# A change to a kernel

A Trainium2 kernel in Tile. Each change is traced through the code before it is run; then its result is given, and at the end why.

## The inputs

From the reference program:

~~~python
D_MODEL = 1024
BATCH = 1
SEQ = 2048
DEPTH = 1
CONV_WIDTH = D_MODEL
CONV_K = 3
N_Q_HEADS = 16
N_KV_HEADS = 4
HEAD_DIM = 64
ATTN_WIDTH = N_Q_HEADS * HEAD_DIM
KV_WIDTH = N_KV_HEADS * HEAD_DIM
WINDOW = 128
BLOCK = 128
N_BRANCHES = 2
EPS = 1e-6
NEG_INF = -1e30
IN_SIZES = (CONV_WIDTH, CONV_WIDTH, CONV_WIDTH, CONV_WIDTH,
            ATTN_WIDTH, KV_WIDTH, KV_WIDTH, ATTN_WIDTH,
            N_BRANCHES * D_MODEL)
IN_COLS = sum(IN_SIZES)
SPLIT_POINTS = tuple(int(c) for c in np.cumsum(IN_SIZES)[:-1])
kernel_name = "hybrid_shortconv_swa_sink_gated_block"
_drawn_inputs = setup_inputs
def setup_inputs(seed: int = 0) -> dict:
    key = jax.random.key(seed)
    ks = jax.random.split(key, 12)
    f32 = jnp.float32
    x = jax.random.normal(ks[0], (BATCH, SEQ, D_MODEL), f32)
    norm_g = 1.0 + 0.05 * jax.random.normal(ks[1], (DEPTH, D_MODEL), f32)
    w_in = jax.random.normal(ks[2], (DEPTH, D_MODEL, IN_COLS), f32) * D_MODEL ** -0.5
    conv_w = jax.random.normal(ks[3], (DEPTH, CONV_K, CONV_WIDTH), f32) * CONV_K ** -0.5
    q_norm_g = 1.0 + 0.05 * jax.random.normal(ks[4], (DEPTH, HEAD_DIM), f32)
    k_norm_g = 1.0 + 0.05 * jax.random.normal(ks[5], (DEPTH, HEAD_DIM), f32)
    sinks = 0.5 * jax.random.normal(ks[6], (DEPTH, N_Q_HEADS), f32)
    w_conv_out = jax.random.normal(ks[7], (DEPTH, CONV_WIDTH, D_MODEL), f32) * CONV_WIDTH ** -0.5
    w_attn_out = jax.random.normal(ks[8], (DEPTH, ATTN_WIDTH, D_MODEL), f32) * ATTN_WIDTH ** -0.5
    gate_b = 0.02 * jax.random.normal(ks[9], (DEPTH, N_BRANCHES * D_MODEL), f32)
    w_out = jax.random.normal(ks[10], (DEPTH, D_MODEL, D_MODEL), f32) * D_MODEL ** -0.5
    return {"x": x, "norm_g": norm_g, "w_in": w_in, "conv_w": conv_w,
            "q_norm_g": q_norm_g, "k_norm_g": k_norm_g, "sinks": sinks,
            "w_conv_out": w_conv_out, "w_attn_out": w_attn_out,
            "gate_b": gate_b, "w_out": w_out}
def setup_inputs(seed=0):
    import zlib
    import numpy as np
    out = dict(_drawn_inputs(seed))
    spreads = {}
    factors = {'q_norm_g': 8.0, 'k_norm_g': 8.0, 'sinks': 200.0, 'gate_b': 8.0}
    for name, (base, spread) in spreads.items():
        noise = np.random.default_rng([zlib.crc32(name.encode()), seed]).standard_normal(out[name].shape)
        drawn = base * np.exp(spread * noise) if base else spread * noise
        out[name] = __import__('jax').numpy.asarray(drawn.astype(out[name].dtype))
    for name, factor in factors.items():
        out[name] = (out[name] * factor).astype(out[name].dtype)
    return out
~~~

## The kernel

This version passes the check below. Parts that the changes do not touch are left out, as marked.

~~~python
from contextlib import ExitStack
import concourse.bass as bass
import concourse.tile as tile
from concourse import mybir
from concourse.masks import make_identity
from concourse._compat import with_exitstack
F32 = mybir.dt.float32
F32R = mybir.dt.float32r
I32 = mybir.dt.int32
AF = mybir.ActivationFunctionType
ALU = mybir.AluOpType
AX = mybir.AxisListType
P = 128
D = 1024
KC = D // P
T = 1024
H = 512
HB = H // P
NB = T // P
NH = 16
NKV = 4
G = NH // NKV
HD = 64
UC = 256
KP = KC // 2
EPS = 1e-6
NEG = -1e30
RSQRT_MAGIC = 0x5F3759DF
WARM = 10
Q_TWO = 0
WOVEN = 4
KV_BIG, W_FROM = 2, 8
W_LOADS = 0
KV_ORDER = 0
N_TAP, N_B = 3 * KC, 2 * KC
C_B, C_Q, C_K = N_TAP, N_TAP + N_B, N_TAP + N_B + 1
C_G = C_K + 1
C_S = C_G + KC
NC = C_S + NKV * 4
NC_WIDE = 96
COL_V, COL_B, COL_C, COL_Z = 0, 1024, 2048, 3072
COL_Q, COL_K, COL_VV, COL_ZA = 4096, 5120, 5376, 5632
COL_GA, COL_GB = 6656, 7680
COLS = {"q": COL_Q, "k": COL_K, "v": COL_VV, "b": COL_B, "ga": COL_GA, "gb": COL_GB, "z": COL_Z, "za": COL_ZA}
LH, UH = slice(0, HD), slice(HD, P)
QUADS = [slice(32 * k, 32 * k + 32) for k in range(4)]
TURN_WAIT = 3
V_, F_, B_, X_, L_, O_, S_ = 4, 2, 4, 9, 10, 13, 15
HALVES = (LH, UH)
FORMS = (1, 8, 5, 6, 2, 7, 3, 4)
# ... lines 51 to 65 stand in the diff
    "z1 z2 z3 za0 za1 za2+za3 ya0+ya1 ya2+ya3 yb0+yb1 yb2+yb3")
SEQ1 = (
    "ga0+ga1 k q0 v q1 q2 cv0 q3 cv1 cv2 b0 cv3 ga3 b1 cv4 cv5 cv6 b2 cv7 gb1 b3 gb3 ga2 gb0 "
    "gb2 z0 z1 z2 z3 za0 za1 za2+za3 ya0+ya1 ya2+ya3 yb0+yb1 yb2+yb3")
STATS_AT = 115
ORDER = (1, 5, 6, 2, 7, 3, 4)
PAIR_PIECES = ((0, 0), (0, 1), (1, 0), (1, 1), (0, 2), (1, 2), (0, 3), (1, 3))
SUM_AT = {5: 0, 6: 1, 7: 2, 4: 3}
RAW_AT = {1: (0, 0), 2: (1, 0), 3: (1, 1)}
SET_AHEAD = 3
Z_AHEAD = 2
Y_AHEAD = 4
SET_STEP = 3
H_AT = (3, 15, 28, 80)
W_AT = [18, 30, 67, 84]
ADD_WAIT = 2
K_LOAD = 4
K_WAIT = 10
H_UP = 3
SUM_WAIT = 6
AT0 = [
    51, 56, 62, 66, 72, 78, 82, 87, 93, 99, 103, 108, 113, 119, 123, 127, 130, 135, 139, 142, 146, 149,
    153, 156, 160, 164, 167, 170, 174, 177, 181, 184]
AT1 = [
    41, 48, 56, 61, 67, 72, 75, 81, 84, 87, 90, 96, 99, 105, 109, 115, 119, 123, 126, 129, 132, 138,
    141, 144, 147, 150, 154, 157, 161, 164, 168, 174]
EVAC = {(0, 0): 3, (1, 1): 4, (0, 1): 5, (1, 0): 6}
@with_exitstack
def block_kernel(
    ctx: ExitStack,
    tc: tile.TileContext,
    x: bass.AP,
    xt: bass.AP,
    consts_in: bass.AP,
    wkv: bass.AP,
    w_in: bass.AP,
    w_conv_out: bass.AP,
    w_attn_out: bass.AP,
    w_out: bass.AP,
    out: bass.AP,
):
    nc = tc.nc
    S = x.shape[1]
    NT = S // T
    x2, out2, xt2, w_in2 = x[0], out[0], xt, w_in
    w_co, w_ao, w_o = w_conv_out, w_attn_out, w_out[0]
    consts = ctx.enter_context(tc.tile_pool(name="consts", bufs=1))
    oppool = ctx.enter_context(tc.tile_pool(name="oppool", bufs=28))
    wpool = ctx.enter_context(tc.tile_pool(name="wpool", bufs=8))
    rawpool = ctx.enter_context(tc.tile_pool(name="rawpool", bufs=4))
    big = ctx.enter_context(tc.tile_pool(name="big", bufs=19))
    upool = ctx.enter_context(tc.tile_pool(name="upool", bufs=2))
    small = ctx.enter_context(tc.tile_pool(name="small", bufs=12))
    ps_x = ctx.enter_context(tc.tile_pool(name="ps_x", bufs=2, space=bass.MemoryType.PSUM))
    ps_y = ctx.enter_context(tc.tile_pool(name="ps_y", bufs=1, space=bass.MemoryType.PSUM))
    ps_s = ctx.enter_context(tc.tile_pool(name="ps_s", bufs=1, space=bass.MemoryType.PSUM))
    ps_m = ctx.enter_context(tc.tile_pool(name="ps_m", bufs=3, space=bass.MemoryType.PSUM))
    dram = ctx.enter_context(tc.tile_pool(name="dram", bufs=1, space=bass.MemoryType.DRAM))
    def slot(shape, dt, name):
        return big.tile(shape, dt, tag="big", name=name)
    def optile(name, shape=(P, 2, H), dt=F32R):
        return oppool.tile(list(shape), dt, tag="op", name=name)
    def x_bank(name):
        return ps_x.tile([P, H], F32, tag="x", name=name)
    def mbank(name):
        return ps_m.tile([P, HB, P], F32, tag="m", name=name)
    ET = mybir.EngineType
    ctx.enter_context(tc.manual_schedule(
        engines={ET.PE, ET.Activation, ET.DVE, ET.Pool, ET.SP}))
    q2d = [[dram.tile([P, 2 * NB, 2, 2, HD], F32, name=f"q2d{t}_{j}") for j in range(NKV)]
           for t in range(NT)]
    kd = [dram.tile([NKV, P, 2, T], F32, name=f"kd{t}") for t in range(NT)]
    vd = dram.tile([NKV, HD, S // HD + 2, P], F32, name="vd")
    rkd = [None] + [dram.tile([NKV, 2 * NB, HD], F32, name=f"rkd{t}") for t in range(1, NT)]
    od = [dram.tile([KC, P, T], F32, name=f"od{t}") for t in range(NT)]
    ocd = [dram.tile([KC, P, T], F32, name=f"ocd{t}") for t in range(NT)]
    ycd = [dram.tile([KC, P, T], F32, name=f"ycd{t}") for t in range(NT)]
    hd = [None] + [dram.tile([KC, P, T], F32, name=f"hd{t}") for t in range(1, NT)]
    sd = {}
    for key in [(k, t) for t in range(NT) for k in "hca"][1:] + [("w", 0)]:
        sd[key] = dram.tile([4, KP, P, H], F32, name="sd" + "_".join(str(i) for i in key))
    yd = [dram.tile([KC, P, T], F32, name=f"yd{t}") for t in range(NT)]
    md = [dram.tile([KC, P, T], F32, name=f"md{t}") for t in range(NT)]
# ... lines 149 to 155 stand in the diff
    nc.vector.memset(zf, 0.0)
    seen = small.tile([P, 1], F32, tag="sx", bufs=3, name="seen")
    nc.scalar.activation(out=seen, in_=zf[:, 0:1], func=AF.Sqrt)
    ident = consts.tile([P, P], F32, name="ident")
    make_identity(nc, ident)
    ones = slot([P, P], F32, "ones")
    nc.gpsimd.memset(ones, 1.0)
    mask_f = slot([P, 2, HD], F32, "mask_f")
    for h in range(2):
        nc.gpsimd.affine_select(
            out=mask_f[:, h, :], in_=ones[:, 0:HD], pattern=[[1, HD]], compare_op=ALU.is_gt,
            fill=0.0, base=h * HD, channel_multiplier=-1)
    mask_i = consts.tile([P, HD], I32, name="mask_i")
    for h in range(2):
        nc.gpsimd.tensor_copy(mask_i[HALVES[h]], mask_f[HALVES[h], h, :])
    negc = consts.tile([P, HD], F32, name="negc")
    nc.gpsimd.memset(negc, NEG)
    sink_r = cols[:, C_S:NC].rearrange("p (j h c) -> p j h c", h=2, c=2)
    nsink_r = consts.tile([P, NKV, 2, 2], F32, name="nsink_r")
    gqk = consts.tile([P, 1], F32, name="gqk")
    hbias = consts.tile([P, 2 * KC], F32, name="hbias")
    def zero_prev():
# ... lines 178 to 183 stand in the diff
        nc.vector.tensor_scalar(
            out=hbias, in0=cols[:, C_B:C_Q], scalar1=0.5, scalar2=None, op0=ALU.mult)
        nc.vector.tensor_scalar(
            out=nsink_r, in0=sink_r, scalar1=-1.0, scalar2=None, op0=ALU.mult)
    def tap(i, c):
        return cols[:, i * KC + c : i * KC + c + 1]
    halo = consts.tile([P, KC, 2], F32, name="halo")
    class Woven:
        def __init__(self):
            self.steps, self.inside = [], False
        def one(self):
            if self.steps and not self.inside:
                self.inside = True
                self.steps.pop(0)()
                self.inside = False
        def chain(self, *steps):
            left = list(steps)
            def step():
                left.pop(0)()
            self.steps.extend([step] * len(steps))
            def upto():
                while left:
                    self.one()
            return upto
        def some(self, n):
            for _ in range(n):
                self.one()
        def __getattr__(self, name):
            f = getattr(nc.vector, name)
            def g(*args, **kw):
                r = f(*args, **kw)
                self.one()
                return r
            return g
    vec = Woven()
    def rsqrt(a, n, name, src, scale, then, root=False):
        r = small.tile([P, n], F32, tag="sm", name=f"{name}_r")
        t = small.tile([P, n], F32, tag="sm", name=f"{name}_t")
        ts, stt = nc.vector.tensor_scalar, nc.vector.scalar_tensor_tensor
        first = lambda: ts(out=a, in0=src, scalar1=scale, scalar2=EPS, op0=ALU.mult, op1=ALU.add)
# ... lines 224 to 228 left out
        else:
            steps = [
# ... lines 231 to 233 left out
                lambda: ts(out=r.bitcast(I32), in0=t.bitcast(I32), scalar1=-1, scalar2=RSQRT_MAGIC,
                           op0=ALU.mult, op1=ALU.add)]
        for _ in range(1 if root else 3):
            steps += [
                lambda: nc.vector.tensor_tensor(out=t, in0=r, in1=r, op=ALU.mult),
                lambda: stt(out=t, in0=t, scalar=-0.5, in1=a, op0=ALU.mult, op1=ALU.mult),
                lambda: stt(out=r, in0=t, scalar=1.5, in1=r, op0=ALU.add, op1=ALU.mult)]
        return vec.chain(*steps, lambda: then(r))
    def split(hi, lo, src):
        nc.scalar.copy(hi, src)
        return vec.tensor_tensor(out=lo, in0=src, in1=hi.bitcast(F32), op=ALU.subtract)
    def add(o, a, b, eng=None):
        return (eng or vec).tensor_tensor(out=o, in0=a, in1=b, op=ALU.add)
    def sub(o, a, b, eng=None):
        return (eng or vec).tensor_tensor(out=o, in0=a, in1=b, op=ALU.subtract)
    def mul(o, a, b, eng=None):
        return (eng or vec).tensor_tensor(out=o, in0=a, in1=b, op=ALU.mult)
# ... lines 251 to 254 left out
    def load_half(i=None):
        if i is None:
# ... lines 257 to 260 left out
        if kind == "R":
            raw = rawpool.tile([P, 2, H], F32, tag="raw", name=name)
            for p in range(2):
                nc.sync.dma_start(raw[:, p], srcs[(2 * h + p) * P : (2 * h + p + 1) * P])
                for c in FIRST_X.get((i, p), ()):
                    xt_load(c, 0)
        else:
            raw = rawpool.tile([P, 2, KP, P], F32, tag="raw", name=name)
            w, c0 = srcs[h]
            if key[0] == "o":
                src = w[:, :, c0 : c0 + P].rearrange("(j p) r c -> r p j c", p=2)
                for p in range(2):
                    nc.sync.dma_start(raw[:, p], src[:, p])
            else:
                nc.sync.dma_start(raw, w[c0 // P].rearrange("r (p j c) -> r p j c", p=2, c=P))
        raws[i] = raw
# ... lines 277 to 283 left out
    def pieces_of(n):
# ... lines 285 to 287 left out
        def two(hi, lo, src):
            return (lambda: nc.scalar.copy(hi, src),
                    lambda: vec.tensor_tensor(
                        out=lo, in0=src, in1=hi.bitcast(F32), op=ALU.subtract))
        if kind == "R":
            return w, []
        if kind:
# ... lines 295 to 301 left out
            def single():
                if n in paired:
                    hl = [slot([P, KP, P], F32R, f"{name}_d{i}") for i in "hl"]
# ... lines 305 to 309 left out
            def sums():
                ra, rb = raws[2 * n], raws[2 * n + 1]
                def f():
                    sub(ra[:, 0], ra[:, 0], rb[:, 0])
                    summed.append(vec.chain(
                        lambda: add(rb[:, 0], rb[:, 0], rb[:, 1]),
                        lambda: sub(rb[:, 1], rb[:, 1], ra[:, 0]),
                        lambda: sub(ra[:, 1], ra[:, 1], rb[:, 1])))
# ... lines 318 to 357 left out
    def force(n, m):
        while m not in ready[n]:
            ab = piece()
            assert ab is not None, (plan[n], m, live)
# ... lines 362 to 374 left out
    def product(ps, u, n, ops, start):
        force(u, n)
        hi, lo = ready[u][n]
        for j in range(KP):
            b = ops[n][j]
# ... lines 380 to 384 left out
        d = done.setdefault(u, set())
        d.add(n)
        live[0] -= sum(c for m, c in USES if n in m and m <= d and not (u in paired and n == 4))
    def spare(name):
        return consts.tile([P, H], F32, tag="s5", bufs=2, name=name)
    def flat_bank(name):
        return mbank(name).rearrange("p b q -> p (b q)")
    def sunit(key, ops, fin, two=False, other=False):
# ... lines 393 to 396 left out
        product(xb, u, 1, ops, True)
# ... lines 398 to 400 left out
        if two:
            product(xb, u, 2, ops, False)
# ... lines 403 to 405 left out
        product(vb, u, 5, ops, True)
# ... lines 407 to 409 left out
        product(Y, u, 6, ops, False)
        add(vb, s5, Y)
        yield
        if not two:
            product(xb, u, 2, ops, False)
            fin(0, 0, xb)
            yield
        product(Y, u, 7, ops, False)
        fin(1, 1, (Y, s5))
        yield
        product(vb, u, 3, ops, False)
        fin(0, 1, vb)
        yield
        product(Y, u, 4, ops, False)
        fin(1, 0, Y)
        yield
    def qunit(key, ops, fin):
        u = unit(key)
        nm = "_".join(str(i) for i in key)
        for q in range(2):
            for i in range(2):
                ps = x_bank(f"Q{nm}_{i}_{q}")
                for p in range(2):
                    force(u, (i, p))
                    hi, lo = ready[u][i, p]
                    for j in range(KP):
                        b = ops[B_AT[p, q]][j]
# ... lines 437 to 444 left out
    def kv_by_token(places, banks):
        for blocks, chunks, last in places:
            for c in chunks:
# ... lines 448 to 452 left out
                for b, k in pairs:
                    if b not in banks:
                        banks[b] = bank_of(b)
                    q, i = divmod(b, HB)
                    x = plain_ops[B_AT[c % 2, q]][c // 2]
                    m, w = terms[k]
                    nc.tensor.matmul(
                        banks[b], lhsT=x[:, m, i * P : (i + 1) * P], rhs=w[c % 2],
                        start=c == 0 and k == 0, stop=c == KC - 1 and k == 2)
                if last and c % 2 and c // 2 < KP - KV_BIG:
                    live[0] -= 2
            yield
    def into(dst, val, vector=False):
        if isinstance(val, tuple):
            add(dst, *val)
        elif vector:
            vec.tensor_copy(dst, val)
        else:
            nc.scalar.copy(dst, val)
    def plain(val, name):
        if isinstance(val, tuple):
            t = slot([P, H], F32, name)
            add(t, *val)
            return t
        return val
    def x_load(t, b, eng):
        xt = optile(f"x{t}_{b}", (P, D), F32)
        r0 = t * T + b * P
        eng.dma_start(xt, x2[r0 : r0 + P, :])
        return xt
    def x_square(xt, ss, i, junk=None):
        nc.scalar.activation(out=xt if junk is None else junk, in_=xt, func=AF.Square, accum_out=ss[:, i : i + 1])
    def x_rsqrt(t, b0, n, ss, dst, root=False):
        ms = small.tile([P, n], F32, tag="sm", name=f"ms{t}_{b0}")
        return rsqrt(ms, n, f"hr{t}_{b0}", ss, 1.0 / D, lambda r: nc.vector.tensor_copy(dst, r), root)
    def x_roots(t, q, rs, pt=None):
        if pt is None:
            pt = mbank(f"ptr{t}_{q}")
        for b in range(HB):
            nc.tensor.transpose(pt[:, b, :], rs[:, b : b + 1].to_broadcast([P, P]), ident)
        rb = slot([P, H], F32, f"rb{t}_{q}")
        nc.scalar.copy(rb, pt.rearrange("p b q -> p (b q)"))
# ... lines 495 to 530 stand in the diff
        op_split(t, m, j, raw[2 * j + src[0], src[1]] if src else st["t4"][j], st["ops"])
    tick = [0]
    at = {}
    def put(n, f):
        at.setdefault(max(n, tick[0] + 1), []).append(f)
    def later(f):
        put(tick[0] + 1, f)
    def run(gen):
        while True:
            tick[0] += 1
            if next(gen, gen) is gen:
                tick[0] -= 1
                return
            hi, lo = (piece() if tick[0] >= W_FROM else None) or (None, None)
            if hi:
                hi()
            fs = at.pop(tick[0], [])
            for f in fs[:3]:
                f()
            if lo:
                lo()
            for f in fs[3:]:
                f()
            ahead_loads()
            vec.some(WOVEN)
    def turn4(src, name):
        pt = mbank(name)
        for b in range(HB):
            nc.tensor.transpose(pt[:, b, :], src[:, b * P : (b + 1) * P], ident)
        return pt
    rtok = consts.tile([P, NB], F32, name="rtok")
    class KV:
        def __init__(self):
            self.banks, self.ss, self.nats = {}, {}, {}
        def squares(self, n):
            q, i = divmod(n, 2)
            if i == 0:
                self.ss[q] = small.tile([P, 4 * HB], F32, tag="ss", bufs=3, name=f"kss0_{q}")
            sq = slot([P, H], F32, f"ksq0_{n}")
            nat = self.nats[n] = slot([P, 2, UC], F32, f"k0_{n}_n")
            for k in range(2):
                b = 2 * n + k
                rooted[q]()
                nc.scalar.activation(
                    out=nat[:, k], in_=self.banks[b][:, 0:UC], func=AF.Copy, scale=rtok[:, b : b + 1])
            nc.scalar.activation(out=sq, in_=nat.rearrange("p k c -> p (k c)"), func=AF.Square)
            put(tick[0] + 1, lambda: vec.tensor_reduce(
                out=self.ss[q][:, i * 8 : (i + 1) * 8], in_=sq.rearrange("p (h d) -> p h d", d=HD),
                axis=AX.X, op=ALU.add))
        def values(self, n):
            rooted[n // 2]()
            for b in (2 * n, 2 * n + 1):
                v = slot([P, NKV, 2, HD], F32R, f"v0_{b}")
                src = self.banks[b][:, UC:].rearrange("p (j d) -> p j d", d=HD)
                r = rtok[:, b : b + 1]
                nc.scalar.activation(out=v[:, :, 0], in_=src, func=AF.Copy, scale=r)
                vec.scalar_tensor_tensor(
                    out=v[:, :, 1], in0=src, scalar=r, in1=v[:, :, 0].bitcast(F32),
                    op0=ALU.mult, op1=ALU.subtract)
# ... lines 590 to 608 left out
    def k_out(t, i, q, src):
        nm = f"k{t}_{i}_{q}"
        hi, lo = slot([P, H], F32R, f"{nm}_h"), slot([P, H], F32R, f"{nm}_l")
        split(hi, lo, src)
# ... lines 613 to 621 left out
    def head_reduce(sq, ss, n):
        vec.tensor_reduce(
            out=ss[:, n * 8 : (n + 1) * 8], in_=sq.rearrange("p (h d) -> p h d", d=HD), axis=AX.X, op=ALU.add)
# ... lines 625 to 628 left out
    def squares_sum(a, name):
# ... lines 630 to 634 left out
        return both, [
            lambda k=k: nc.vector.tensor_tensor(
                out=both[QUADS[k]], in0=av[QUADS[k], k % 2], in1=got[QUADS[k]], op=ALU.add)
            for k in range(4)]
    def fin_q(t, j):
        by_pe = t == 0 and BY_PE[j]
        ss = small.tile([P, 32 if by_pe else 64], F32, tag="ss" if by_pe else "ss4", bufs=3 if by_pe else 2, name=f"qss{t}_{j}")
        left = [4]
        def fin(i, q, val):
            nm = f"q{t}_{j}_{i}_{q}"
            qt = slot([P, H], F32, f"{nm}_t")
            into(qt, val)
            wait = Q_PARTS[j] if t == 0 else 0
            if wait:
                put(tick[0] + wait, lambda: parts(i, q, qt))
            else:
                parts(i, q, qt)
            def sums():
                if by_pe:
                    pt = turn4(qt, f"pt{nm}")
                else:
                    pt = mbank(f"pt{nm}")
                    vec.transpose(out=pt.rearrange("p b q -> p (b q)"), in_=qt)
                sq = head_square(pt, nm)
                put(tick[0] + 1, lambda: reduce(sq))
            def reduce(sq):
                if by_pe:
                    head_reduce(sq, ss, 2 * i + q)
                else:
                    n = 2 * i + q
                    vec.tensor_reduce(
                        out=ss[:, n * 16 : (n + 1) * 16], in_=sq.rearrange("p (h d) -> p h d", d=32),
                        axis=AX.X, op=ALU.add)
                left[0] -= 1
                if left[0] == 0:
                    put(tick[0] + 1, rms)
            put(tick[0] + 1 + (Q_SUMS[j] if t == 0 else TURN_WAIT), sums)
        def parts(i, q, qt):
            nm = f"q{t}_{j}_{i}_{q}"
            hi, lo = slot([P, H], F32R, f"{nm}_h"), slot([P, H], F32R, f"{nm}_l")
            nc.scalar.activation(out=hi, in_=qt, func=AF.Copy, scale=gqk)
            vec.scalar_tensor_tensor(
# ... lines 677 to 683 stand in the diff
            if by_pe:
                head_rms(ss, f"q{t}_{j}", by_query, t == 0 and ROOT[j])
            else:
                both, adds = squares_sum(ss, f"q{t}_{j}")
                vec.chain(*adds)
                head_rms(both, f"q{t}_{j}", by_query, t == 0 and ROOT[j])
        def by_query(r):
            rq = consts.tile([P, 2, HB, 2, 2], F32, tag="rq", bufs=4, name=f"rq{t}_{j}")
            if not by_pe:
                vec.tensor_copy(rq, r.rearrange("p (c q b h) -> p q b h c", c=2, q=2, h=2))
                rqs[t, j] = rq
                return
            rv = r.rearrange("p (c q b e) -> p q b c e", c=2, q=2, e=2)
            for e in range(2):
                for h in range(2):
                    vec.tensor_copy(rq[HALVES[e], :, :, h, :], rv[HALVES[h], :, :, :, e])
            rqs[t, j] = rq
        return fin
    def fin_k(t):
        ss = small.tile([P, 64], F32, tag="ss4", bufs=2, name=f"kss{t}")
        kts = {}
        def fin(i, q, val):
            nm = f"k{t}_{i}_{q}"
            kt = slot([P, H], F32, f"{nm}_t")
            into(kt, val)
            def sums():
                pt = mbank(f"pt{nm}")
                vec.transpose(out=pt.rearrange("p b q -> p (b q)"), in_=kt)
                sq = head_square(pt, nm)
                put(tick[0] + 1, lambda: reduce(sq))
            def reduce(sq):
                kts[i, q] = kt
                n = 2 * i + q
                vec.tensor_reduce(
                    out=ss[:, n * 16 : (n + 1) * 16], in_=sq.rearrange("p (h d) -> p h d", d=32),
                    axis=AX.X, op=ALU.add)
                if len(kts) == 4:
                    put(tick[0] + 1, rms)
            put(tick[0] + 1, sums)
        def rms():
            both, adds = squares_sum(ss, f"k{t}")
            vec.chain(*adds)
            head_rms(both, f"k{t}", kept)
        def kept(r):
            rt = small.tile([P, 32], F32, tag="sm", name=f"k{t}_rt")
            vec.transpose(out=rt, in_=r)
            for a in range(4):
                e, s = divmod(a, 2)
                for i in range(2):
                    to = rkd[t][2 * i + e, :, s * 32 : (s + 1) * 32]
                    nc.gpsimd.dma_start(to, rt[32 * a + 16 * i : 32 * a + 16 * i + 16])
# ... lines 735 to 738 left out
        def load(i, q):
            rb = rows[i, q] = slot([P, H], F32, f"k{t}_{i}_{q}_r")
            for e in range(2):
                src = rkd[t][2 * i + e, q * NB : (q + 1) * NB].rearrange("n x -> (n x)")
                nc.gpsimd.dma_start(rb[HALVES[e]], src.unsqueeze(0).to_broadcast([HD, H]))
# ... lines 744 to 748 left out
    def fin_v(t):
        def fin(i, q, val):
            nm = f"v{t}_{i}_{q}"
            vt = slot([P, H], F32, f"{nm}_t")
            into(vt, val)
            def turn():
                pt = turn4(vt, f"pt{nm}")
                hb = (t * NB + q * HB + 1) * 2
                for e in range(2):
                    v = slot([P, HB, 2, HD], F32R, f"{nm}_{e}")
                    split(v[:, :, 0], v[:, :, 1], pt[:, :, HALVES[e]])
                    for n, half in enumerate(HALVES):
                        to = vd[2 * i + e, :, hb : hb + 2 * HB].rearrange(
                            "k (b n) d -> k b n d", n=2)[:, :, n]
                        nc.gpsimd.dma_start(
                            to, v[half].bitcast(F32).rearrange("p b l d -> p b (l d)"))
            put(tick[0] + 1, turn)
        return fin
    lows = [consts.tile([P, 2, 2 * P], F32R, name=f"lows{i}") for i in range(2)]
    for kz in lows:
        nc.gpsimd.memset(kz.bitcast(F32), 0.0)
    def att_load(t, j, b):
# ... lines 771 to 773 left out
        q2 = slot([P, 2, 2, P], F32R, f"q2_{nm}")
# ... lines 775 to 777 left out
        kq = slot([P, 2, 2 * P], F32R, f"kq_{nm}")
# ... lines 779 to 785 left out
        for kt, k0, to, n in blocks:
            here, there = slice(to * P, (to + n) * P), slice(k0 * P, (k0 + n) * P)
# ... lines 788 to 791 left out
    def att_load_v(t, j, b):
        v2 = slot([P, 4, P], F32R, f"v2_{t}_{j}_{b}")
        hb = (t * NB + b) * 2
        v4 = v2.bitcast(F32).rearrange("p n d -> p (n d)")
        src = vd[j, :, hb : hb + 4].rearrange("k n d -> k (n d)")
# ... lines 797 to 802 left out
    def att_scores(t, j, b, ld):
# ... lines 804 to 808 left out
        for h in range(2):
# ... lines 810 to 813 left out
            for n, (to, w, x_) in enumerate(high + low if h else low + high):
                nc.tensor.matmul(
                    to, lhsT=w, rhs=x_, start=n == 0, stop=n == 2, skip_group_check=h == 1)
        sg = sp.rearrange("p h c k -> p (h c) k")
        m = mask_i.unsqueeze(1).to_broadcast([P, G, HD])
        if first:
            vec.copy_predicated(
                sg[:, :, 2 * HD : 3 * HD], m, negc.unsqueeze(1).to_broadcast([P, G, HD]))
            vec.tensor_copy(sg[:, 0:2, HD : 2 * HD], negc.unsqueeze(1).to_broadcast([P, 2, HD]))
        else:
            vec.copy_predicated(sg[:, :, 2 * HD : 3 * HD], m, sg[:, :, 0:HD])
        st = small.tile([P, 6, G], F32, tag="st", name=f"st{nm}")
        vec.tensor_reduce(out=st[:, 0], in_=sg[:, :, HD : 3 * HD], axis=AX.X, op=ALU.max)
        mul(st[:, 5].rearrange("p (h c) -> p h c", c=2), st[:, 0].rearrange("p (h c) -> p h c", c=2), rv)
        vec.scalar_tensor_tensor(
            out=st[:, 1], in0=st[:, 5], scalar=-1.0, in1=nsink_r[:, j].rearrange("p h c -> p (h c)"),
            op0=ALU.mult, op1=ALU.min)
        add(st[:, 2], sink_r[:, j].rearrange("p h c -> p (h c)"), st[:, 1])
        return sg, st, rv
    def att_exp(t, j, b, got):
        sg, st, rv = got
        nc.scalar.activation(out=st[:, 3], in_=st[:, 2], func=AF.Exp)
        p = slot([P, G, P], F32, f"p{t}_{j}_{b}")
        for i in range(G):
            nc.scalar.activation(
                out=p[:, i, :], in_=sg[:, i, HD : 3 * HD], func=AF.Exp, bias=st[:, 1, i : i + 1],
                scale=rv[:, i // 2, i % 2 : i % 2 + 1], accum_out=st[:, 4, i : i + 1])
        return p, st
    def att_norm(got):
        p, st = got
        add(st[:, 5], st[:, 4], st[:, 3])
        vec.reciprocal(out=st[:, 0], in_=st[:, 5])
        mul(p, p, st[:, 0].unsqueeze(2).to_broadcast([P, G, P]))
        return p
    def att_flip(t, j, b, p):
        nm = f"{t}_{j}_{b}"
        f = slot([P, G * P], F32, f"f{nm}")
        vec.transpose(out=f, in_=p.rearrange("p g (b r) -> p b g r", r=32))
# ... lines 852 to 854 left out
    def att_back(t, j, b, fd):
        x = slot([P, G, P], F32, f"x{t}_{j}_{b}")
        src = fd.rearrange("(a r) (b x) -> b r a x", a=4, b=4)
# ... lines 858 to 860 left out
    def att_turn(t, j, b, pt):
        nm = f"{t}_{j}_{b}"
        xh, xl = slot([P, G, P], F32R, f"xh{nm}"), slot([P, G, P], F32R, f"xl{nm}")
        y = slot([P, G, P], F32R, f"yp{nm}")
# ... lines 865 to 867 left out
    def att_low(got):
        pt, xh, xl, y = got
        vec.tensor_tensor(out=xl, in0=pt, in1=xh.bitcast(F32), op=ALU.subtract)
# ... lines 871 to 893 left out
    def att_out(t, j, b, po):
        pov = po.rearrange("p (h e s c q) -> p h e s c q", h=2, e=2, s=2, c=2)
        o = slot([P, 2, 2, P], F32, f"o{t}_{j}_{b}")
# ... lines 897 to 899 left out
    def att_sum(t, j, b, o):
        to = od[t][2 * j : 2 * j + 2, :, b * P : (b + 1) * P].rearrange(
            "c (e d) q -> d (c e) q", d=HD)
        nc.sync.dma_start(to, o[LH].rearrange("p c e q -> p (c e) q"))
        put(tick[0] + ADD_WAIT, lambda: nc.gpsimd.dma_start(
            to, o[UH].rearrange("p c e q -> p (c e) q"), accum_op=ALU.add))
    def fin_cv(t, k, ys):
# ... lines 907 to 919 left out
        def edge():
            if t == 0:
                vec.memset(u[:, 0:2], 0.0)
# ... lines 923 to 926 left out
            for h in range(2):
                y = ys[k, h] = slot([P, H], F32, f"y{t}_{k}_{h}")
                nc.scalar.activation(out=y, in_=u[:, h * H : h * H + H], func=AF.Copy, scale=tap(0, k))
            put(tick[0] + 1, lambda: taps(0))
            put(tick[0] + 2, lambda: taps(1))
        def taps(h):
            y = ys[k, h]
            for i in (1, 2):
                vec.scalar_tensor_tensor(
                    out=y, in0=u[:, h * H + i : h * H + i + H], scalar=tap(i, k), in1=y,
                    op0=ALU.mult, op1=ALU.add)
# ... lines 938 to 946 left out
    def fin_g(t, w, j):
        def fin(i, q, val):
            k = 2 * j + i
            th = slot([P, H], F32, f"th{t}_{w}_{k}_{q}")
            def act(src):
                nc.scalar.activation(
                    out=th, in_=src, func=AF.Tanh, bias=hbias[:, w * KC + k : w * KC + k + 1], scale=0.5)
                nc.sync.dma_start(gd[t][w][k, :, hs(q)], th)
            if isinstance(val, tuple):
                add(th, *val)
# ... lines 957 to 960 left out
    def sums_of(key, j, r, eng, n0=None):
        def first():
            sub(r[0, 0], r[0, 1], r[0, 0])
            eng.dma_start(sd[key][0, j], r[0, 0])
            sub(r[0, 1], r[1, 1], r[0, 1])
            eng.dma_start(sd[key][2, j], r[0, 1])
        def second():
            sub(r[1, 1], r[1, 1], r[0, 0])
            eng.dma_start(sd[key][1, j], r[1, 1])
            sub(r[1, 0], r[1, 0], r[1, 1])
            eng.dma_start(sd[key][3, j], r[1, 0])
        if n0 is not None:
# ... lines 973 to 980 left out
    def load_set(key, n0, ops):
        nm = "_".join(str(i) for i in key)
        raw = raw_of(key)
        for idx, m in enumerate(ORDER):
            for jj in range(2):
# ... lines 986 to 988 left out
                else:
                    p, q = RAW_AT[m]
                    src = raw[p, js, :, hs(q)]
                got = []
                def ld(m=m, jj=jj, src=src, got=got):
# ... lines 994 to 999 left out
                    else:
                        for i in range(2):
                            got.append(slot([P, H], F32, f"in{nm}_{m}_{jj}_{i}"))
                            nc.sync.dma_start(got[i], src[i])
                def put_in(i, m=m, jj=jj, got=got):
                    o = new_op(nm, m, 2 * jj + i, ops)
                    split(o[:, 0], o[:, 1], got[i])
# ... lines 1007 to 1010 left out
    def fin_z(t, j, src, nm, key, to, at_of, eng):
        got, left = {}, [4]
        second, first = sums_of(key, j, got, eng)
        steps = [lambda: put(tick[0] + 1 + SUM_WAIT, second), lambda: put(tick[0] + 1, first)]
        def load(i, q):
            o = got[i, q] = slot([P, H], F32, f"{nm}in{t}_{j}_{i}_{q}")
# ... lines 1017 to 1019 left out
        def fin(i, q, val):
            k = 2 * j + i
            s = slot([P, H], F32, f"{nm}s{t}_{k}_{q}")
# ... lines 1023 to 1025 left out
            def last():
                o = got[i, q]
                mul(o, o, s)
                if (i, q) != (0, 1):
                    later(lambda: eng.dma_start(to[k, :, hs(q)], o))
# ... lines 1031 to 1033 left out
            if isinstance(val, tuple):
                add(s, *val)
# ... lines 1036 to 1039 left out
    def fin_y(t, w, j, at_of):
        th = {}
        nm = "ya" if w == 0 else "yb"
        def get(i, q):
            k = 2 * j + i
            th[i, q] = slot([P, H], F32, f"th{nm}{t}_{k}_{q}")
            nc.sync.dma_start(th[i, q], gd[t][w][k, :, hs(q)])
        for (i, q), e in EVAC.items():
            put(at_of(e) - Y_AHEAD, lambda i=i, q=q: get(i, q))
        def fin(i, q, val):
# ... lines 1050 to 1052 left out
            vec.scalar_tensor_tensor(
                out=m, in0=m, scalar=1.0, in1=val, op0=ALU.add, op1=ALU.mult)
            if w:
                nc.gpsimd.dma_start(md[t][k, :, hs(q)], m, accum_op=ALU.add)
# ... lines 1057 to 1059 left out
    def fin_o(n):
# ... lines 1061 to 1063 left out
        def get(i, q):
            xr = xrs[i, q] = slot([P, H], F32, f"xr{n}_{i}_{q}")
            nc.sync.dma_start(xr, x2[rows_of(i), hs(q)])
        def fin(i, q, val):
            o = plain(val, f"o{n}_{i}_{q}")
            xr = xrs[i, q]
            vec.scalar_tensor_tensor(
                out=xr, in0=o, scalar=0.5, in1=xr, op0=ALU.mult, op1=ALU.add)
            nc.sync.dma_start(out2[rows_of(i), hs(q)], xr)
        return fin, get
    def w_prep(n0):
        for j in range(KP):
            r = {}
            def ld(j=j, r=r):
                for p in range(2):
                    for q in range(2):
                        r[p, q] = slot([P, H], F32, f"wo_{j}_{p}_{q}")
# ... lines 1081 to 1085 left out
        st = x_state(t)
# ... lines 1087 to 1107 left out
    def h_prep(t, n0):
        st = x_state(t)
        rb = {}
        def roots(q):
            if q == 0:
                rb["banks"] = ps_s.tile([P, 2, HB, P], F32, tag="s", name=f"ptr{t}")
            rb[q] = x_roots(t, q, st["rt"][q], rb["banks"][:, q])
        for q in range(2):
            put(n0 + H_AT[0] + q, lambda q=q: roots(q))
        for j in range(KP):
            r = {}
            def ld(q, j=j, r=r):
# ... lines 1120 to 1124 left out
                for p in range(2):
                    if j >= H_UP:
                        r[p, q] = slot([P, H], F32, f"h{t}_{q}_{2 * j + p}")
# ... lines 1128 to 1130 left out
            def norm(q, j=j, r=r):
                for p in range(2):
                    x_norm(r[p, q], 2 * j + p, rb[q])
# ... lines 1134 to 1145 left out
    NJ = KC // 2
    for t in range(NT):
# ... lines 1148 to 1154 left out
        for word in (SEQ0, SEQ1)[t].split():
            both_ = word.split("+")
            for name in both_:
                if len(both_) > 1:
                    paired.add(len(plan))
# ... lines 1160 to 1165 left out
                elif j is None:
# ... lines 1167 to 1171 left out
    for n in range(S // P // 2):
        t, c0 = divmod(2 * n * P, T)
        if n < 2:
            paired.add(len(plan))
        s(("o", n), (md[t], c0), (md[t], c0 + P))
    state = {}
    def x_state(t):
        return state.setdefault(t, {"raw": {}, "ops": {}, "x": {}, "ss": {}})
    st = x_state(0)
    raw, ops, xs = st["raw"], st["ops"], st["x"]
    xts, plain_ops = {}, {}
    FIRST_X = {(0, 0): (1,), (0, 1): (2, 3), (1, 0): (4,), (1, 1): (5,), (2, 0): (6,), (2, 1): (7,)}
    def xt_load(c, q):
        if c not in xts:
            xts[c] = optile(f"xt{c}", (P, T), F32)
        h = raw[c, q] = xts[c][:, hs(q)]
# ... lines 1188 to 1193 left out
    def plain_op(c, q):
        o = new_op("p", B_AT[c % 2, q], c // 2, plain_ops)
        h = raw[c, q]
        nc.scalar.activation(out=o[:, 0], in_=h, func=AF.Copy, scale=gain(c))
        vec.scalar_tensor_tensor(
            out=o[:, 1], in0=h, scalar=gain(c), in1=o[:, 0].bitcast(F32),
            op0=ALU.mult, op1=ALU.subtract)
    for n in range(2):
        open_prep()
    for n in range(KC // 2):
        u, h = divmod(n, 2)
        if n < KP - KV_BIG:
            live[0] += 2
            w = [[v[:, p * H : (p + 1) * H] for p in range(2)] for v in wpair(f"wkv{n}")]
        else:
            w = [[slot([P, H], F32R, f"wkv{n}_{p}{i}") for p in range(2)] for i in "hl"]
        ready[u][h] = w
        rawlive[0] -= 1
        for p in range(2):
            if n == p == 0:
                vec.tensor_copy(w[0][p], raws[n][:, p])
                plain_op(0, 0)
                sub(w[1][p], raws[n][:, p], w[0][p].bitcast(F32))
            else:
                plain_op(2 * n + p, 0)
                split(w[0][p], w[1][p], raws[n][:, p])
    used[0] = 2
    def first_w(n):
        if n == W_LOADS:
            for _ in range(2):
                load_half()
    def rows(q):
        for b in range(q * HB, (q + 1) * HB):
            xs[b] = x_load(0, b, nc.sync)
    first_w(3)
    rows(0)
    first_w(2)
    for c in range(KC):
        xt_load(c, 1)
    first_w(1)
    rows(1)
    def stats(q, i0):
        if i0 == 0:
            st["ss"][q] = small.tile([P, HB], F32, tag="sx", bufs=3, name=f"ss0_{q}")
        for i in range(i0, i0 + 2):
            x_square(xs[q * HB + i], st["ss"][q], i)
    rooted = {}
    def roots(q):
        rooted[q] = x_rsqrt(0, q * HB, HB, st["ss"][q], rtok[:, q * HB : (q + 1) * HB], True)
    def turned(q):
        rooted[q]()
        if q == 0:
# ... lines 1246 to 1253 stand in the diff
            lambda: stats(1, 0), lambda: stats(1, 2), lambda: roots(1), lambda: turned(1))):
        put(n, f)
    for c in (0, 2, 4, 6, 1, 3, 5, 7):
        put(OP_P[c], lambda c=c: plain_op(c, 1))
    for c in (0, 2, 4, 6, 1, 3, 5, 7):
        put(OP_L[c], lambda c=c: norm_l(0, c, st))
    def forms(i):
        for j in range(KP):
            put(OP_F[KP * i + j], lambda j=j: form(0, FORMS[i], j, st))
    def each(i, f):
        for j in range(KP):
            put(OP_S[KP * i + j], lambda j=j: f(j))
    def rights(p):
        for j in range(KP):
            put(OP_R[2 * j + p], lambda c=2 * j + p: norm_r(0, c, st))
    forms(0)
    rights(0)
    forms(1)
    each(0, lambda j: first_sum(j, st))
    forms(2)
    rights(1)
# ... lines 1275 to 1283 stand in the diff
    kv = KV()
    for n in range(4):
        put(KV_AT["p"][n], lambda n=n: kv.squares(n))
        put(KV_AT["v"][n], lambda n=n: kv.values(n))
    for q in range(2):
        put(KV_AT["r"][q], lambda q=q: kv.rms(q))
    halves = {}
    def bank_of(b):
        if b == 0:
            return Y0
        if b in (2, 3):
            return x_bank(f"kv{b}")
        if b in (1, 4, 5):
            return mbank(f"kv{b}").rearrange("p b q -> p (b q)")
        if b % 2 == 0:
            halves[b] = ps_s.tile([P, 2, H], F32, tag="s", name=f"kv{b}")
        return halves[b - b % 2][:, b % 2]
    first = [(range(HB), (c,), False) for c in range(KC)]
    run(kv_by_token(first, kv.banks))
    zero_prev()
    run(kv_by_token([((4 + 2 * n, 5 + 2 * n), (2 * k, 2 * k + 1), n == 1) for n, k in (
        ((0, 0), (0, 1), (0, 2), (0, 3), (1, 0), (1, 1), (1, 2), (1, 3)),
        ((0, 0), (0, 1), (1, 0), (1, 1), (0, 2), (0, 3), (1, 2), (1, 3)),
        ((0, 0), (1, 0), (0, 1), (1, 1), (0, 2), (1, 2), (0, 3), (1, 3)))[KV_ORDER]], kv.banks))
    def attention(t, places):
        for r, n in enumerate(places):
            j, b = divmod(r, NB)
            got = {}
            def step(k, f, got=got):
                def g():
                    got[k] = f(got)
                return g
            put(n - 5, step("l", lambda g, j=j, b=b: att_load(t, j, b)))
            put(n + V_, step("v", lambda g, j=j, b=b: att_load_v(t, j, b)))
            put(n, step("s", lambda g, j=j, b=b: att_scores(t, j, b, g["l"])))
            put(n + 1, step("e", lambda g, j=j, b=b: att_exp(t, j, b, g["s"])))
            put(n + 2, step("n", lambda g: att_norm(g["e"])))
            put(n + F_, step("f", lambda g, j=j, b=b: att_flip(t, j, b, g["n"])))
            put(n + B_, step("b", lambda g, j=j, b=b: att_back(t, j, b, g["f"])))
            put(n + X_, step("x", lambda g, j=j, b=b: att_turn(t, j, b, g["b"])))
            put(n + L_, step("w", lambda g: att_low(g["x"])))
# ... lines 1325 to 1328 left out
        (ka, oa, fa), (kb, ob, fb) = units
        run(both(sunit(ka, oa, fa), sunit(kb, ob, fb, other=True)))
    tick0 = 0
    for t in range(NT):
        ops = state[t]["ops"]
# ... lines 1334 to 1337 left out
        def unit_of(name, at_of):
            key, j = name.rstrip("0123456789"), int(name[-1]) if name[-1].isdigit() else None
            o = {"ya": opa, "yb": opb}.get(key, ops)
# ... lines 1341 to 1361 left out
        for word in (SEQ0, SEQ1)[t].split():
# ... lines 1363 to 1369 left out
            if word == "yb2+yb3":
                load_set(("h", t + 1) if t + 1 < NT else ("w", 0), n, x_state(t + 1)["ops"])
            names = word.split("+")
# ... lines 1373 to 1375 left out
            elif t == 0 and word == "q0":
                run(qunit(("q", 0, 0), ops, fin_q(0, 0)))
# ... lines 1378 to 1380 left out
    for n, (fin, get) in enumerate(fins):
# ... lines 1382 to 1384 left out
        for k in range(1 + pair_):
            for i, iq in enumerate(((0, 0), (1, 1), (0, 1), (1, 0))):
                put(tick[0] + 1 + i * (1 + pair_), lambda iq=iq, get=fins[n + k][1]: get(*iq))
        if pair_:
            paired_units([(("o", k), state[NT]["ops"], fins[k][0]) for k in range(2)])
        else:
            run(sunit(("o", n), state[NT]["ops"], fin))
    assert not at, sorted(at)
def _layout(np, x, norm_g, w_in, conv_w, q_norm_g, k_norm_g, sinks, w_conv_out, w_attn_out, gate_b,
# ... lines 1394 to 1398 left out
    def branch(a):
        return a.reshape(KP, 2, P, -1, P).transpose(3, 2, 1, 0, 4).reshape(-1, P, KC * P)
    s = sinks.reshape(NKV, 1, 2, 2).transpose(3, 0, 1, 2)
    s = np.broadcast_to(s[:, None], (2, HD, NKV, 2, 2)).reshape(P, NKV * 4)
    cols = [by_chunk(conv_w), by_chunk(gate_b), twice(q_norm_g), twice(k_norm_g), by_chunk(norm_g), s]
    return {"x": x, "xt": x[0].T, "consts": np.concatenate(cols, axis=1),
# ... lines 1405 to 1423 left out
~~~

## The check

Each version is built for the chip and then run in the instruction-level simulator with its race detector on. The run must end, and the outputs must be finite and agree with the reference within bounds. A version can fail by a data race, a semaphore race, a deadlock, NaN or inf, wrong values, a read of memory that it has not written, or a refusal by the build. The simulator fills memory that was never written with NaN and refuses most reads of bytes that still belong to an earlier tile. Tile gives a tile its slot at its first write; tiles of one tag take their slots in the order in which the code first writes them, while other ready work may be reordered; a deadlock over slots is found when the kernel is built.

## Change 1, to the kernel above

~~~diff
--- before.py
+++ after.py
@@ -51,15 +51,16 @@
 Q_PARTS = [1, 4, 4, 0]
 Q_SUMS = [8, 7, 6, 3]
 ROOT = (1, 1, 1, 0)
-BY_PE = [1, 1, 1, 0]
+BY_PE = [1, 1, 0, 0]
 OP_X = [1, 1, 1, 7, 7, 7, 8, 11]
 OP_P = [3, 2, 3, 4, 4, 4, 5, 6]
 OP_L = [7, 8, 7, 7, 8, 7, 9, 7]
 OP_R = [11, 13, 13, 14, 12, 14, 11, 14]
 OP_F = [
-    10, 15, 8, 12, 12, 18, 17, 19, 16, 16, 21, 22, 24, 22, 24, 24, 11, 15, 8, 11, 25, 23, 23, 25, 14,
+    10, 13, 8, 12, 12, 18, 17, 19, 16, 16, 18, 19, 24, 22, 24, 24, 11, 15, 8, 11, 25, 23, 23, 25, 14,
     15, 19, 17, 29, 29, 29, 29]
-OP_S = [15, 16, 16, 19, 21, 17, 23, 23, 20, 19, 22, 22, 27, 21, 23, 28]
+OP_S = [12, 14, 13, 13, 17, 17, 19, 20, 13, 19, 18, 20, 27, 21, 23, 28]
+MINUS = (1, 3, 6, 7)
 OP_K = [11, 12, 18, 22, 8, 13, 20, 32, 15, 31, 26, 28, 39, 36]
 SEQ0 = (
     "q0 q1 q2 q3 cv0 cv1 cv2 cv3 b0 cv4 cv5 b1 b2 cv6 cv7 b3 ga0 gb2 gb1 ga2 gb0 ga1 gb3 ga3 z0 "
@@ -149,7 +150,8 @@
     gd = [[dram.tile([KC, P, T], F32, name=f"gd{t}_{i}") for i in range(2)] for t in range(NT)]
     def hs(q):
         return slice(q * H, (q + 1) * H)
-    cols = consts.tile([P, NC_WIDE], F32, name="cols")[:, 0:NC]
+    wide = consts.tile([P, NC_WIDE], F32, name="cols")
+    cols, ngain = wide[:, 0:NC], wide[:, NC_WIDE - KC :]
     nc.scalar.dma_start(cols, consts_in)
     zero = slot([P, H], F32R, "zero")
     zf = zero.bitcast(F32)
@@ -178,6 +180,8 @@
         for j in range(NKV):
             nc.gpsimd.dma_start(vd[j, :, 0:2].rearrange("k n d -> k (n d)"), zf[LH, 0 : 2 * P])
     def prep_cols():
+        nc.vector.tensor_scalar(
+            out=ngain, in0=cols[:, C_G : C_G + KC], scalar1=-1.0, scalar2=None, op0=ALU.mult)
         nc.vector.tensor_scalar(
             out=gqk, in0=cols[:, C_Q : C_Q + 1], scalar1=cols[:, C_K : C_K + 1],
             scalar2=HD ** -0.5, op0=ALU.mult, op1=ALU.mult)
@@ -495,36 +499,45 @@
         return rb
     def gain(c):
         return cols[:, C_G + c : C_G + c + 1]
-    def x_norm(h, c, rb):
+    def x_norm(h, c, rb, minus=False):
         vec.scalar_tensor_tensor(
-            out=h, in0=h, scalar=gain(c), in1=rb, op0=ALU.mult, op1=ALU.mult)
+            out=h, in0=h, scalar=ngain[:, c : c + 1] if minus else gain(c), in1=rb,
+            op0=ALU.mult, op1=ALU.mult)
     def new_op(nm, m, j, ops):
         o = optile(f"op{nm}_{m}_{j}")
         ops.setdefault(m, {})[j] = o
         return o
     def op_split(t, m, j, src, ops):
         o = new_op(f"h{t}", m, j, ops)
-        split(o[:, 0], o[:, 1], src)
+        if m not in MINUS:
+            split(o[:, 0], o[:, 1], src)
+            return
+        nc.scalar.activation(out=o[:, 0], in_=src, func=AF.Copy, scale=-1.0)
+        vec.scalar_tensor_tensor(
+            out=o[:, 1], in0=src, scalar=-1.0, in1=o[:, 0].bitcast(F32),
+            op0=ALU.mult, op1=ALU.subtract)
     def raw_load(t, q, c, st):
         h = st["raw"][c, q] = slot([P, H], F32, f"h{t}_{q}_{c}")
         nc.gpsimd.dma_start(h, xt2[c * P : (c + 1) * P, t * T + q * H : t * T + (q + 1) * H])
     def norm_l(t, c, st):
-        x_norm(st["raw"][c, 0], c, st["rb"][0])
-    def third(c, st):
-        raw = st["raw"]
-        sub(raw[c - 1, 1], raw[c, 1], raw[c - 1, 1])
+        x_norm(st["raw"][c, 0], c, st["rb"][0], c % 2 == 0)
     def norm_r(t, c, st):
-        x_norm(st["raw"][c, 1], c, st["rb"][1])
+        x_norm(st["raw"][c, 1], c, st["rb"][1], c % 2 == 1)
+    def gather(o, a):
+        nc.gpsimd.dma_start(o, a, accum_op=ALU.add)
     def first_sum(j, st):
         raw = st["raw"]
-        sub(raw[2 * j, 0], raw[2 * j, 1], raw[2 * j, 0])
+        gather(raw[2 * j, 0], raw[2 * j, 1])
     def second_sum(j, st):
         raw = st["raw"]
-        sub(raw[2 * j, 0], raw[2 * j + 1, 1], raw[2 * j, 0])
-    def last_sum(j, st, to=None):
+        gather(raw[2 * j, 0], raw[2 * j + 1, 1])
+    def third(j, st):
         raw = st["raw"]
-        o = st.setdefault("t4", {})[j] = raw[2 * j, 0] if to is None else to
-        sub(o, raw[2 * j + 1, 0], raw[2 * j, 0])
+        gather(raw[2 * j, 1], raw[2 * j + 1, 1])
+    def last_sum(j, st):
+        raw = st["raw"]
+        o = st.setdefault("t4", {})[j] = slot([P, H], F32, f"t4_{j}")
+        add(o, raw[2 * j + 1, 0], raw[2 * j, 0])
     def form(t, m, j, st):
         raw = st["raw"]
         src = {8: (0, 1), 1: (0, 0), 2: (1, 0), 3: (1, 1), 5: (0, 0), 6: (0, 0), 7: (0, 1)}.get(m)
@@ -677,7 +690,7 @@
                 out=lo, in0=qt, scalar=gqk, in1=hi.bitcast(F32), op0=ALU.mult, op1=ALU.subtract)
             for e in range(2):
                 for half, src in ((LH, hi), (UH, lo)):
-                    nc.gpsimd.dma_start(
+                    (nc.sync if t == j == 0 else nc.gpsimd).dma_start(
                         q2d[t][j][half, q * 2 * HB : (q + 1) * 2 * HB, i, e, :],
                         src[HALVES[e]].bitcast(F32).rearrange("p (b x) -> p b x", x=HD))
         def rms():
@@ -1246,8 +1259,6 @@
             rooted["banks"] = ps_s.tile([P, 2, HB, P], F32, tag="s", name="ptr0")
         st.setdefault("rb", {})[q] = x_roots(
             0, q, rtok[:, q * HB : (q + 1) * HB], rooted["banks"][:, q])
-    def t4(j):
-        last_sum(j, st, slot([P, H], F32, f"t4_{j}"))
     put(1, prep_cols)
     for n, f in zip(OP_X, (
             lambda: stats(0, 0), lambda: stats(0, 2), lambda: roots(0), lambda: turned(0),
@@ -1275,9 +1286,9 @@
     each(1, lambda j: second_sum(j, st))
     forms(3)
     forms(4)
-    each(2, lambda j: third(2 * j + 1, st))
+    each(2, lambda j: third(j, st))
     forms(5)
-    each(3, t4)
+    each(3, lambda j: last_sum(j, st))
     forms(6)
     forms(7)
     KV_AT = {"p": OP_K[:4], "v": OP_K[4:8], "r": OP_K[8:10], "b": OP_K[10:]}
~~~

### Trace

1. Hunks in order.
 - `BY_PE[2]` goes 1→0. `OP_F` moves form 1 j=1 (15→13) and form 5 j=2,3 (21,22→18,19). `OP_S` is rewritten for ten of the first twelve sums. `MINUS` is new.
 - The `cols` tile is kept as `wide`, and `ngain` is its last KC=8 columns.
 - `prep_cols` writes `ngain`.
 - `x_norm` gains `minus`. `op_split` negates for forms in `MINUS`. `norm_l` negates even chunks, `norm_r` odd chunks. Three sums become accumulating Pool DMAs inside the `xt` tiles (tag "op"), and `last_sum` allocates `t4_{j}` (tag "big").
 - `fin_q.parts` sends q2d writes for t=j=0 through `nc.sync`.
 - The helper `t4` goes, and the `each` calls follow.

2. `ngain`. C_B=24, C_Q=40, C_K=41, C_G=42, C_S=50, NC=66. The load `nc.scalar.dma_start(cols, consts_in)` fills columns 0..65 and `ngain` is 88..95, so nothing overlaps. The writer is `prep_cols` at `put(1, ...)`, and the first reader is `norm_l` at tick 7. Its source, columns 42..49, comes from that load. Each read `ngain[:, c : c + 1]` is a [P,1] F32 scalar starting at partition 0. This access is written before it is read.

3. Are the signs consistent? Let B00, B10, B01, B11 be the normalised chunk pair by half, the first index being the chunk parity. Now raw00=-B00, raw10=B10, raw01=B01, raw11=-B11.
 - First: raw00 = -B00+B01; the old one was B01-B00. Equal, and form 5 is not in `MINUS`.
 - Second: raw00 = B01-B00-B11; the old one was B11-B01+B00. Negated, and form 6 is in `MINUS`.
 - Third: raw01 = B01-B11; the old one was B11-B01. Negated, and form 7 is in `MINUS`.
 - Last: B10+raw00 = B10-(B11-B01+B00). Equal to the old form 4, not in `MINUS`.
 - Forms 1 and 3 read -B00 and -B11 and are in `MINUS`; 8 and 2 read B01 and B10 and are not.
 The negated split writes hi=-src, then lo=(src·-1)-hi, the same split of -src. The printed `h_prep` calls `x_norm(r[p, q], 2 * j + p, rb[q])` with the default sign, and `load_set` uses `split` directly, so those paths do not see the new signs.

4. Does each sum still fall between the right reads? Equal ticks keep put order: norm_l, forms 0, rights 0, forms 1, first, forms 2, rights 1, second, and so on.
 - j=0: norm_l 7 and 8; form 1 10; norm_r c0 11; first 12; form 8 12; norm_r c1 13, put before third 13; form 3 14; form 5 16; second 17; form 6 24; form 7 25; last 27; form 4 29.
 - j=1: norm_l 7,7; form 1 13; norm_r 13 and 14; first 14, with its source from 13; form 5 16; second 17; form 8 18; third 19; last 21; form 6 22; form 7 23.
 - j=2: norm_l c4 8, put before form 1 at 8; norm_r 12 and 14; first 13; form 8 17; form 5 18; third 18; second 19; form 6 24; form 7 23; last 23.
 - j=3: norm_l 9 and 7; form 1 12; norm_r 11 and 14; first 13; form 8 19; form 5 19; second and third 20; form 6 24; form 7 25; last 28.
 Form 2 reads raw10 at 11, 15, 8, 11, after its norm; form 3 at 14, 15, 19, 17 follows norm_r. `OP_P` ends at 6, so the plain reads precede normalisation. No value is taken from the wrong stage.

5. Are the accumulating DMAs ordered? The Trainium skill's DMA page warns that an accumulate reads its destination and writes later, and that queue order does not order two DMAs. For j=0, `gather(raw[0, 0], raw[0, 1])` reads columns 512..1023 of `xt0` and the third sum then writes them; first and second both write columns 0..511. Both operands are views of `xts[c]`, a pool tile, so Tile records the write-after-read and write-after-write and waits on the earlier DMA. Readers such as form 5 get a read-after-write wait. Nothing remains unordered.

6. Is the operand form legal? Source and destination are F32 SBUF slices [128,512], 2 KiB contiguous per partition, with partitions in dim 0 only. The DMA page ties accumulate to GpSimd, which issues it, and there is no cast. The destination names each element once. SBUF is a case that page mentions for accumulates. Legal.

7. Does the "op" pool of 28 slots jam, given forms allocated earlier? Tiles before the forms: 8 `xt`, 8 x rows, 16 plain operands. The x rows end at `stats`, ticks 1 and 7. The q=0 plain operands end with ticks 1..8 of the first token pass. The second pass runs ticks 9..16 and its n=1 part frees two q=1 operands per tick at 13, 14, 15, 16. Thus at tick 8 there are 12 free slots, growing to 20 at 16.
 Forms allocated cumulatively: tick 8: 2; 10: 3; 11: 5; 12: 7; 13: 8; 14: 9; 15: 11; 16: 13; 17: 15; 18: 17; 19: 20. With eight `xt` live, tick 19 totals exactly 28. No allocation waits on a later read.
 The next is form 6 j=1 at 22, count 21. `xt3` has its last read in `last_sum` j=1 at 21, so a slot is coming. From 22 onward the cumulative counts equal the earlier schedule's. Form tiles are also requested before consumers, since the altered forms only move earlier.

8. Could the Pool or SP queue close a cycle? Each gather waits on norms, forms or gathers emitted before it. `last_sum` waits on gathers emitted before it. SP's q2d writes wait on `hi` and `lo`, written just above them, and on q0, whose operands were emitted before. The t4 allocations keep ticks 27, 21, 23, 28, so the "big" order of that group is kept. All printed edges point back in emission order.

9. The sync move: `src[HALVES[e]].bitcast(F32)` into F32 DRAM is no cast and no accumulate, so an SP queue may carry it. q2d is a DRAM pool tile, so its reader is ordered by Tile whatever the queue.

10. `BY_PE[2]=0`. Query 2 takes the branch of j=3: DVE transpose into `mbank` (F32 PSUM write), a 64-column `ss` in tag "ss4" with bufs=2, and `squares_sum`. Does q3 need a third "ss4"? q2 and q3 are two tiles, and `kss1` is only first written in the next t. The four reduces write columns n·16..n·16+15, n=0..3: all 64. `by_query` takes 32 columns as (c q b h) = 2·2·4·2, which `rq` holds. The new combination is `ROOT[2]=1` with `both`; the root steps are left out, but `a` and `r` are sized by `n` and both routes regroup 32 columns. The bodies of `head_rms` and `squares_sum` are partly left out.

11. Fewer `vec` calls pop fewer woven steps: twelve sums no longer do. `vec.some(WOVEN)` still pops four a tick, and `rooted[q]()` forces what `turned` and `values` need. `rqs[0, 2]` is first needed by place r=16 at AT0[16]=130 plus its base, far after q2. The delay closes.

12. Weighing: no fault was found. The riskiest new access is the third sum's accumulate into raw01 beside the first sum's read of it and form 8; tile tracking of `xts[c]` plus the tick order 12, 12, 13 for j=0 closes it. Next is the exactly full "op" pool at tick 19, which fits at 28. Residual doubt lies in left-out lines of the q2 path. The forecast is that the version passes.

Verdict before the run: it passes the check (chance of passing: 80 in 100).

### Result

The version passed the check. It also gave the right result on a Trainium2 chip.

## Why change 1 passed

A near version was refused by the build:

~~~text
ValueError: Not enough space for pool "small" with 3.65625 kb per partition, max_allocated=0 in MemoryType.SB. There was 3.625 kb per partition left
  Pool allocated at kernel.py:119
  line 1431, in kernel: block_kernel(tc, *args)
~~~

From that version to this one:

~~~diff
--- before.py
+++ after.py
@@ -58,7 +58,7 @@
 OP_R = [11, 13, 13, 14, 12, 14, 11, 14]
 OP_F = [
-    10, 13, 8, 12, 12, 18, 17, 19, 17, 18, 21, 22, 22, 23, 25, 26, 11, 15, 8, 11, 25, 23, 23, 25, 14,
+    10, 13, 8, 12, 12, 18, 17, 19, 16, 16, 18, 19, 24, 22, 24, 24, 11, 15, 8, 11, 25, 23, 23, 25, 14,
     15, 19, 17, 29, 29, 29, 29]
-OP_S = [13, 14, 14, 14, 18, 19, 22, 23, 14, 19, 18, 20, 21, 22, 25, 26]
+OP_S = [12, 14, 13, 13, 17, 17, 19, 20, 13, 19, 18, 20, 27, 21, 23, 28]
 MINUS = (1, 3, 6, 7)
 OP_K = [11, 12, 18, 22, 8, 13, 20, 32, 15, 31, 26, 28, 39, 36]
@@ -151,5 +151,6 @@
     def hs(q):
         return slice(q * H, (q + 1) * H)
-    cols = consts.tile([P, NC_WIDE], F32, name="cols")[:, 0:NC]
+    wide = consts.tile([P, NC_WIDE], F32, name="cols")
+    cols, ngain = wide[:, 0:NC], wide[:, NC_WIDE - KC :]
     nc.scalar.dma_start(cols, consts_in)
     zero = slot([P, H], F32R, "zero")
@@ -179,5 +180,4 @@
         for j in range(NKV):
             nc.gpsimd.dma_start(vd[j, :, 0:2].rearrange("k n d -> k (n d)"), zf[LH, 0 : 2 * P])
-    ngain = consts.tile([P, KC], F32, name="ngain")
     def prep_cols():
         nc.vector.tensor_scalar(
@@ -537,9 +537,10 @@
     def last_sum(j, st):
         raw = st["raw"]
-        gather(raw[2 * j + 1, 0], raw[2 * j, 0])
+        o = st.setdefault("t4", {})[j] = slot([P, H], F32, f"t4_{j}")
+        add(o, raw[2 * j + 1, 0], raw[2 * j, 0])
     def form(t, m, j, st):
         raw = st["raw"]
-        p, q = {8: (0, 1), 1: (0, 0), 2: (1, 0), 3: (1, 1), 5: (0, 0), 6: (0, 0), 7: (0, 1), 4: (1, 0)}[m]
-        op_split(t, m, j, raw[2 * j + p, q], st["ops"])
+        src = {8: (0, 1), 1: (0, 0), 2: (1, 0), 3: (1, 1), 5: (0, 0), 6: (0, 0), 7: (0, 1)}.get(m)
+        op_split(t, m, j, raw[2 * j + src[0], src[1]] if src else st["t4"][j], st["ops"])
     tick = [0]
     at = {}
~~~

The place where it could most easily have broken is SBUF space. The near version gave the negated gains their own tile, `ngain = consts.tile([P, KC], F32, name="ngain")`: KC = 8 F32 values, 32 bytes per partition of data. Its build stopped at pool "small", which needed 3.65625 KiB with 3.625 KiB left: short by 0.03125 KiB, exactly 32 bytes.

The passing version takes the same eight values from padding that already existed. The `cols` tile is NC_WIDE = 96 columns wide, while NC = 24+16+1+1+8+16 = 66, so `wide[:, NC_WIDE - KC :]` is columns 88..95, untouched by the load into 0..65. No pool grows, and "small" fits with nothing to spare. The rule, that the pools together must fit the partition, comes from the message; the match of 32 bytes comes from the code.

The other differing lines (`OP_F`, `OP_S`, `last_sum`, `form`) alter order and a "big" slot tile, not a pool's size, since that pool's `bufs=19` is fixed and it already holds other [P, H] F32 tiles, such as `rb`.

The values hold because every negated sum is split by a form in `MINUS = (1, 3, 6, 7)`, and the gathers act on pool tiles whose accesses Tile orders.

The trace in hindsight. The forecast was right. Steps 3 to 6 decided the arithmetic and the ordering; step 2 placed `ngain` in columns 88..95 and showed no overlap, but did not draw the space consequence, which was the tight margin. Step 7 says "No allocation waits on a later read" after counting slots by tick; it assumed when slots come free, and the `kv_by_token` lines that use the plain operands are partly left out, so this was an estimate. Step 10 rested on left-out lines of `head_rms` and `squares_sum`, as it said. The pass settles the slot order of step 7 and the q2 path of step 10; the chip's right result backs the signs and the accumulating DMAs.

To carry over. When a change adds a small constant to a kernel whose SBUF is nearly full, check whether it opens a new tile or reuses padding of an existing one: here 32 bytes per partition decided whether the build found room.
